# A change to a kernel

A Trainium2 kernel in Tile. Each change is traced through the code before it is run; then its result is given, and at the end why.

## The inputs

From the reference program:

~~~python
D_MODEL = 1024
BATCH = 1
SEQ = 512
DEPTH = 1
LRU_WIDTH = 1024
LRU_BLOCKS = 16
LRU_BLOCK_W = LRU_WIDTH // LRU_BLOCKS
CONV_WIDTH = 4
LRU_C = 8.0
HEAD_DIM = 64
N_Q_HEADS = 16
N_KV_HEADS = 4
Q_PER_KV = N_Q_HEADS // N_KV_HEADS
ATTN_WIDTH = N_Q_HEADS * HEAD_DIM
KV_WIDTH = N_KV_HEADS * HEAD_DIM
WINDOW = 128
BLOCK = 128
ROPE_THETA = 10000.0
D_FF = 2816
MACARON_SCALE = 0.5
NORM_EPS = 1e-6
MASK_VALUE = -1e30
IN_WIDTH = 2 * LRU_WIDTH + ATTN_WIDTH + 2 * KV_WIDTH + 2 * D_MODEL
IN_SPLITS = (
    LRU_WIDTH,
    2 * LRU_WIDTH,
    2 * LRU_WIDTH + ATTN_WIDTH,
    2 * LRU_WIDTH + ATTN_WIDTH + KV_WIDTH,
    2 * LRU_WIDTH + ATTN_WIDTH + 2 * KV_WIDTH,
    2 * LRU_WIDTH + ATTN_WIDTH + 2 * KV_WIDTH + D_MODEL,
)
kernel_name = "hybrid_rglru_swa_sink_macaron_block"
_drawn_inputs = setup_inputs
def setup_inputs(seed: int = 0) -> dict:
    key = jax.random.key(seed)
    ks = jax.random.split(key, 24)
    def nrm(k, shape, scale):
        return jax.random.normal(k, shape, jnp.float32) * scale
    def gain(k, shape):
        return 1.0 + 0.05 * jax.random.normal(k, shape, jnp.float32)
    u = jax.random.uniform(ks[13], (DEPTH, LRU_WIDTH), jnp.float32, minval=0.9, maxval=0.999)
    a0 = u ** (1.0 / LRU_C)
    lam = jnp.log(a0) - jnp.log1p(-a0)
    return {
        "x": nrm(ks[0], (BATCH, SEQ, D_MODEL), 1.0),
        "ffn1_pre_g": gain(ks[1], (DEPTH, D_MODEL)),
        "ffn1_w_gu": nrm(ks[2], (DEPTH, D_MODEL, 2 * D_FF), D_MODEL ** -0.5),
        "ffn1_w_down": nrm(ks[3], (DEPTH, D_FF, D_MODEL), D_FF ** -0.5),
        "ffn1_post_g": gain(ks[4], (DEPTH, D_MODEL)),
        "mix_pre_g": gain(ks[5], (DEPTH, D_MODEL)),
        "w_in": nrm(ks[6], (DEPTH, D_MODEL, IN_WIDTH), D_MODEL ** -0.5),
        "conv_w": nrm(ks[7], (DEPTH, CONV_WIDTH, LRU_WIDTH), CONV_WIDTH ** -0.5),
        "conv_b": nrm(ks[8], (DEPTH, LRU_WIDTH), 0.01),
        "lru_w_a": nrm(ks[9], (DEPTH, LRU_BLOCKS, LRU_BLOCK_W, LRU_BLOCK_W), LRU_BLOCK_W ** -0.5),
        "lru_b_a": nrm(ks[10], (DEPTH, LRU_WIDTH), 0.01),
        "lru_w_x": nrm(ks[11], (DEPTH, LRU_BLOCKS, LRU_BLOCK_W, LRU_BLOCK_W), LRU_BLOCK_W ** -0.5),
        "lru_b_x": nrm(ks[12], (DEPTH, LRU_WIDTH), 0.01),
        "lru_lambda": lam,
        "attn_sinks": nrm(ks[14], (DEPTH, N_Q_HEADS), 0.5),
        "w_proj_lru": nrm(ks[15], (DEPTH, LRU_WIDTH, D_MODEL), LRU_WIDTH ** -0.5),
        "w_proj_attn": nrm(ks[16], (DEPTH, ATTN_WIDTH, D_MODEL), ATTN_WIDTH ** -0.5),
        "w_out": nrm(ks[17], (DEPTH, D_MODEL, D_MODEL), D_MODEL ** -0.5),
        "mix_post_g": gain(ks[18], (DEPTH, D_MODEL)),
        "ffn2_pre_g": gain(ks[19], (DEPTH, D_MODEL)),
        "ffn2_w_gu": nrm(ks[20], (DEPTH, D_MODEL, 2 * D_FF), D_MODEL ** -0.5),
        "ffn2_w_down": nrm(ks[21], (DEPTH, D_FF, D_MODEL), D_FF ** -0.5),
        "ffn2_post_g": gain(ks[22], (DEPTH, D_MODEL)),
    }
def setup_inputs(seed=0):
    import zlib
    import numpy as np
    out = dict(_drawn_inputs(seed))
    spreads = {}
    factors = {'lru_b_a': 32.715, 'lru_b_x': 22.541, 'attn_sinks': 4.726, 'ffn2_post_g': 3.575}
    for name, (base, spread) in spreads.items():
        noise = np.random.default_rng([zlib.crc32(name.encode()), seed]).standard_normal(out[name].shape)
        drawn = base * np.exp(spread * noise) if base else spread * noise
        out[name] = __import__('jax').numpy.asarray(drawn.astype(out[name].dtype))
    for name, factor in factors.items():
        out[name] = (out[name] * factor).astype(out[name].dtype)
    return out
~~~

## The kernel

This version passes the check below. Parts that the changes do not touch are left out, as marked.

~~~python
from contextlib import ExitStack
import concourse.bass as bass
import concourse.tile as tile
from concourse import mybir
from concourse.masks import make_identity
from concourse._compat import with_exitstack
F32 = mybir.dt.float32
F32R = mybir.dt.float32r
AF = mybir.ActivationFunctionType
ALU = mybir.AluOpType
AX = mybir.AxisListType
PSUM = bass.MemoryType.PSUM
DRAM = bass.MemoryType.DRAM
P = 128
LRU_LAG = (2, 2)
ATT_LAG = (3, 2)
WARM = 10
JSTD = {"f1": 6, "f2": 4}
FEATURE_LAG = {"b1": (7, 9, 7, 3), "b2": (1, 1, 5, 6)}
ATT_GATES = (2, 3, 4, 5, 6, 7)
T = 512
NT = T // P
D = 1024
KD = D // P
FF = 2816
KF = FF // P
KS = KF // 2
GROUPS = ((0, 4), (4, 4), (8, 4), (12, 4), (16, 3), (19, 3))
KHALVES = ((0, 1, 4), (2, 3, 5))
EPS = 1e-6
NH = 16
NKV = 4
HD = 64
SQRT_2_PI = 0.7978845608028654
GELU_C = 0.044715
@with_exitstack
def hybrid_block_kernel(ctx, tc, x, xt, g1, w_first, gains, gu1, gs1, dn1, w_x, w_gate, w_q, w_k, w_v, w_gl, w_ga, w_pl, w_pa,
                        w_o, gu2, gs2, dn2, vecs, bd, sinks, rope, mask, out):
    nc = tc.nc
    V, A, G, PE, SP = nc.vector, nc.scalar, nc.gpsimd, nc.tensor, nc.sync
    const = ctx.enter_context(tc.tile_pool(name="const", bufs=1))
    big = ctx.enter_context(tc.tile_pool(name="big", bufs=19))
    t4p = ctx.enter_context(tc.tile_pool(name="t4p", bufs=8))
    t2p = ctx.enter_context(tc.tile_pool(name="t2p", bufs=10))
    small = ctx.enter_context(tc.tile_pool(name="small", bufs=8))
    psum = ctx.enter_context(tc.tile_pool(name="psum", bufs=8, space=PSUM))
    dram = ctx.enter_context(tc.tile_pool(name="dram", bufs=1, space=DRAM))
    def bank(name):
        return psum.tile([P, 512], F32, name=name, tag="bank")
    def t4(name, dtype=F32):
        return t4p.tile([P, 1024], dtype, name=name, tag="t4")
    def t2(name, dtype=F32):
        return t2p.tile([P, 512], dtype, name=name, tag="t2")
    def b8(name, shape, dtype=F32):
        return big.tile(shape, dtype, name=name, tag="b8")
    def sm(name, n=1):
        return small.tile([P, n], F32, name=name, tag=f"sm{n}")
# ... lines 58 to 60 left out
    osums = dram.tile([P, 4, 4 * 512], F32, name="osums")
    osum = [osums[:, i, :] for i in range(4)]
    for gu, dn in ((gu1, dn1), (gu2, dn2)):
        worder += [gu[j, i] for j in range(gu.shape[0]) for i in range(2)]
        caps.append(len(worder))
        sums = [dram.tile([P, KS * 512], F32, name=f"wsum{len(wsum)}{i}") for i in range(4)]
        s1, s2, s3, s4 = sums
        wsum[len(wsum)] = (dn, sums)
        for w in (dn[0], dn[1], s4, s2, s1, s3, dn[3]):
            worder += [w[:, i:min(i + 1024, KS * 512)] for i in range(0, KS * 512, 1024)]
        if gu is gu1:
            worder += [w_x[c] for c in range(4)] + [w_k[i] for i in range(2)] + [w_v[i] for i in range(2)]
            worder += [w_x[c] for c in range(4, 8)] + [w_q[i] for i in range(4)]
            worder += [w_gate[c] for c in range(8)] + [w_q[i] for i in range(4, 8)]
            worder += [w[c] for c in range(8) for w in (w_gl, w_pl)]
            worder += [w[c] for c in range(8) for w in (w_ga, w_pa)]
            t1, t2_, t3, t4_ = osum
            for w in (w_o[0], w_o[1], t2_, t1, w_o[3], t3, t4_):
                worder += [w[:, i:i + 1024] for i in (0, 1024)]
    AHEAD = 2
    RAHEAD = [3]
    raws = []
    wready = []
    wdma = []
    wpos = [0]
    caps.append(len(worder))
    wcap = [caps[0]]
    def wload(upto):
        while len(raws) < min(upto, wcap[0]):
            n = len(raws)
            raw = t4(f"wraw{n}")[:, :worder[n].shape[-1]]
            wdma.append(SP.dma_start(raw, worder[n]))
            raws.append(raw)
    whi = []
    def wround(upto):
        while len(whi) < min(upto, wcap[0]):
            n = len(whi)
            wload(n + 1)
            w = b8(f"w{n}", [P, 2, 1024], F32R)[:, :, :worder[n].shape[-1]]
            A.copy(w[:, 0, :], raws[n])
            whi.append(w)
    def wsplit(upto, eng=V):
        while len(wready) < min(upto, wcap[0]):
            n = len(wready)
            wround(n + 1)
            w = whi[n]
            eng.tensor_tensor(out=w[:, 1, :], in0=raws[n], in1=w[:, 0, :].bitcast(F32),
                            op=ALU.subtract)
            wready.append((w[:, 0, :], w[:, 1, :]))
            wload(n + 1 + RAHEAD[0])
    def wget():
        i = wpos[0]
        wpos[0] += 1
        wsplit(i + 1 + AHEAD)
        return wready[i]
    def wnow():
        i = wpos[0]
        wpos[0] += 1
        wsplit(i + 1)
        return wready[i]
    live = []
    def run(gens):
        gens = list(gens)
        while gens:
            for gen in list(gens):
                n = next(gen, -1)
                if n is None:
                    continue
                gens.remove(gen)
                if n > 0:
                    live.append([gen, n])
    def start(gen):
        run([gen])
    def tick():
        for item in list(live):
            item[1] -= 1
            if item[1] <= 0:
                n = next(item[0], None)
                if n is None:
                    live.remove(item)
                else:
                    item[1] = n
    def mm3(o, ah, al, bh, bl, start, stop, reopen=False):
        PE.matmul(o, lhsT=ah, rhs=bh, start=start, stop=False, skip_group_check=reopen)
        PE.matmul(o, lhsT=ah, rhs=bl, start=False, stop=False, skip_group_check=reopen)
        PE.matmul(o, lhsT=al, rhs=bh, start=False, stop=stop, skip_group_check=reopen)
    def gain_pair(i, n, name):
        t = b8(name, [P, 2, D])
        for j in range(n):
            (SP if name == "g_pre1" else A).dma_start(t[:, j, :], gains[i + j].partition_broadcast(P))
        return t[:, 0, :], t[:, 1, :]
    xv = x.rearrange("(t p) d -> t p d", p=P)
    ov = out.rearrange("(t p) d -> t p d", p=P)
    warm = t2("warm", F32R)
    V.memset(warm.bitcast(F32), 0.0)
    wtab = sm("wtab")
    A.activation(wtab, warm.bitcast(F32)[:, :1], AF.Tanh)
    wb = bank("warm")
    for i in range(WARM):
        PE.matmul(wb, lhsT=warm[:, :P], rhs=warm, start=i == 0, stop=i == WARM - 1)
    g1v = const.tile([P, KD], F32, name="g1v")
# ... lines 162 to 165 left out
    for k in range(KD):
        xk, wk = xs[k // 4][:, k % 4, :], wf[k // 4][:, k % 4, :]
        SP.dma_start(xk, xt[k])
        SP.dma_start(wk, w_first[k])
        first_in.append((xk, wk))
    xin = []
    for t in range(NT):
        wload(min(t + 1, RAHEAD[0]))
        xin.append(t4(f"x_{t}"))
        SP.dma_start(xin[t], xv[t])
    ident = const.tile([P, P], F32, name="ident")
    make_identity(nc, ident)
    ones = t2("ones", F32R)[:, :P]
    G.memset(ones.bitcast(F32), 1.0)
    mhalf = const.tile([P, 1], F32, name="mhalf")
    G.memset(mhalf, -0.5)
    def rstd(ms, name):
        r = sm(name)
        G.tensor_tensor(out=r, in0=ms, in1=mhalf, op=ALU.pow)
        return r
    def new_u(name):
        return [[b8(f"{name}{p}{i}", [P, 4, T], F32R) for i in range(2)] for p in "hl"]
    def at(u, part, k, tok):
        return u[part][k // 4][:, k % 4, tok]
    def to_features(un, t, u, name, raw=None):
        keep = []
        for half in range(2):
            b = bank(f"{name}tp{t}{half}")
            for i in range(4):
                k = 4 * half + i
                PE.transpose(out=b[:, i * P:(i + 1) * P], in_=un[:, k * P:(k + 1) * P], identity=ident)
            bv = b.rearrange("p (k t) -> p k t", k=4)
            ts_ = slice(t * P, (t + 1) * P)
            uh, ul = u[0][half][:, :, ts_], u[1][half][:, :, ts_]
            A.copy(uh, bv)
            V.tensor_tensor(out=ul, in0=bv, in1=uh.bitcast(F32), op=ALU.subtract)
            if raw is not None:
                keep.append((raw[half][:, :, ts_], bv))
        for z, bv in keep:
            A.copy(z, bv)
    def feat_chunk(b, w, u, tok):
        wh, wl = w
        for k in range(KD):
            ks = slice(k * P, (k + 1) * P)
            mm3(b[:, tok], wh[:, ks], wl[:, ks], at(u, 0, k, tok), at(u, 1, k, tok), k == 0, k == KD - 1)
    ALL = slice(0, T)
    HALVES = (slice(0, T // 2), slice(T // 2, T))
    def first_four(u, name, done):
        first = []
        for i in range(4):
            first.append((wget(), bank(f"{name}{i}")))
        for tok in HALVES:
            for i, (w, b) in enumerate(first):
                feat_chunk(b, w, u, tok)
                tick()
                if tok is HALVES[1]:
                    done(i, b)
    def first_six(u, name, done, early):
        first = []
        for i in range(6):
            first.append((wnow(), bank(f"{name}{i}")))
            if i < 5:
                wsplit(wpos[0] + 1)
            feat_chunk(first[i][1], first[i][0], u, HALVES[0])
            tick()
        for i, (w, b) in enumerate(first):
            if i == 2:
                early()
            if i >= 4:
                wsplit(wpos[0] + i - 3)
            feat_chunk(b, w, u, HALVES[1])
            tick()
            done(i, b)
    def split_chunk(p, ph, pl, i):
        A.copy(ph[:, i, :], p[:, i, :])
        V.tensor_tensor(out=pl[:, i, :], in0=p[:, i, :], in1=ph[:, i, :].bitcast(F32), op=ALU.subtract)
    def gate_up(u, name, first, fast, then, rs=None, j0=2):
        ps = []
        def slot(j):
            g = j // 4 if j < 16 else 4 + (j >= 19)
            if g == len(ps):
                ps.append(b8(f"{name}p{g}", [P, GROUPS[g][1], T]))
            return ps[g][:, j - GROUPS[g][0], :]
        def tail(j, bg, bu):
            dst = slot(j)
            s = t2(f"{name}s{j}")
            if rs is not None:
                gs, us = t2(f"{name}gs{j}"), t2(f"{name}us{j}")
                V.tensor_tensor(out=gs, in0=bg, in1=rs(), op=ALU.mult)
                V.tensor_tensor(out=us, in0=bu, in1=rs(), op=ALU.mult)
                bg, bu = gs, us
            A.activation(s, bg, AF.Tanh, scale=0.5)
            V.scalar_tensor_tensor(out=s, in0=s, scalar=1.0, in1=bg, op0=ALU.add, op1=ALU.mult)
            V.scalar_tensor_tensor(out=dst, in0=s, scalar=0.5, in1=bu, op0=ALU.mult, op1=ALU.mult)
        bs = []
        def done(i, b):
            bs.append(b)
            if i % 2 == 1:
                tail(i // 2, bs[i - 1], b)
        run = paired(fast, name, slot, then(ps))
        loads = []
        def early():
            if not loads:
                loads.append(next(run))
        first(u, f"{name}f", done, early)
        for j in range(j0, JSTD[name]):
# ... lines 272 to 281 left out
            tail(j, *bb)
        while live:
            tick()
        for _ in run:
            pass
    def paired(fast, name, slot, then):
# ... lines 288 to 291 left out
        def load(k):
            if k < n:
                st[k]["L"], st[k]["R"] = (t4(f"{name}{z}{k}").rearrange("p (a b) -> p a b", a=2) for z in "LR")
                for i, z in ((1, "L"), (0, "R")):
                    SP.dma_start(st[k][z].rearrange("p a b -> p (a b)"), src[k, i])
        def sums(k):
            d = st[k]
            L, R = d["L"], d["R"]
            d["M"] = M = t4(f"{name}M{k}").rearrange("p (a b) -> p a b", a=2)
            d["N"] = N = t2(f"{name}N{k}")
            for o, a, b in ((M[:, 1], R[:, 1], L[:, 0]), (L[:, 0], L[:, 0], L[:, 1]), (M[:, 0], R[:, 1], L[:, 0]),
                            (N, R[:, 0], M[:, 0])):
                V.tensor_tensor(out=o, in0=a, in1=b, op=ALU.add)
        def parts(k, w):
            d = st[k]
            raw = d["RMLN"[w - 1]]
            if w == 4:
                d["W4"] = t4(f"{name}W4{k}", F32R).rearrange("p (s b) -> p s b", s=2)
            else:
                d[f"W{w}"] = b8(f"{name}W{w}{k}", [P, 2, 2, 512], F32R)
            t = d[f"W{w}"]
            A.copy(t[:, 0], raw)
            V.tensor_tensor(out=t[:, 1], in0=raw, in1=t[:, 0].bitcast(F32), op=ALU.subtract)
        def product(i, k, start):
            d = st[k]
            o = d[" XYXQXXQ"[i]][:, lo_]
            w, slot = {1: (1, 1), 2: (1, 0), 3: (4, None), 4: (3, 1), 5: (3, 0), 6: (2, 0), 7: (2, 1)}[i]
            t = d[f"W{w}"]
            wh, wl = (t[:, 0], t[:, 1]) if slot is None else (t[:, 0, slot], t[:, 1, slot])
            bh, bl = mv[i]
            for k4 in range(4):
                ks = slice(k4 * P, (k4 + 1) * P)
                mm3(o, wh[:, ks], wl[:, ks], bh[:, k4, :], bl[:, k4, :], start and k4 == 0, k4 == 3, True)
        def snap(k, key):
            d = st[k]
            if key == "s1":
                d["sn"] = t2(f"{name}sn{k}")
                d["s1"], d["s2"] = d["sn"][:, lo_], d["sn"][:, hi_]
            if key == "sW":
                d["sW"] = t2(f"{name}sw{k}")[:, lo_]
            A.copy(d[key], d["X"][:, lo_])
        def add(k, key):
            d = st[k]
            if key == 11:
                d["a"], d["b"] = t2(f"{name}ca{k}"), t2(f"{name}cb{k}")
                V.tensor_tensor(out=d["a"][:, lo_], in0=d["Y"][:, lo_], in1=d["s1"], op=ALU.add)
            elif key == 22:
                V.tensor_tensor(out=d["b"][:, hi_], in0=d["Q"][:, lo_], in1=d["sW"], op=ALU.add)
            else:
                V.tensor_tensor(out=d["b"][:, lo_], in0=d["Q"][:, lo_], in1=d["s2"], op=ALU.add)
# ... lines 342 to 361 left out
        sums(0)
        parts(0, 1)
        parts(0, 2)
        yield
        dn, (s1, s2, s3, s4) = wsum[0 if name == "f1" else 1]
        plan = ((s1, dn[2], dn[3]), (s3, dn[0], dn[2]), (s2, dn[0], s1), (s4, dn[1], s2))
        cuts = [slice(i, min(i + 2048, KS * 512)) for i in range(0, KS * 512, 2048)]
        plan = [(o[:, c], a[:, c], b[:, c]) for o, a, b in plan for c in cuts]
        def presum(k):
            if k < len(plan):
                SP.dma_start(plan[k][0], plan[k][1])
            if 0 <= k - 2 < len(plan):
                G.dma_start(plan[k - 2][0], plan[k - 2][2], accum_op=ALU.add)
        def period(k):
            c, o, d = k < n, k - 1, k + 1
            if k == n - 1:
                wcap[0] = caps[caps.index(wcap[0]) + 1]
                wload(wpos[0] + RAHEAD[0])
            if k >= 2:
                add(k - 2, 21)
                finish(k - 2)
            if d < n:
                sums(d)
                parts(d, 1)
            if c:
                st[k]["X"], st[k]["Y"], st[k]["Q"] = (bank(f"{name}{z}{k}") for z in "XYQ")
# ... lines 388 to 397 left out
            if k == n - 1:
                wsplit(wpos[0] + AHEAD)
                next(then)
            if k == n:
                next(then)
            if c:
                product(6, k, False)
                product(7, k, True)
                if d < n:
                    parts(d, 2)
                snap(k, "s2")
            if o >= 0:
                product(3, o, False)
                product(4, o, False)
            if c:
                parts(k, 3)
                parts(k, 4)
            if k == n - 1:
                next(then)
                wsplit(wpos[0] + AHEAD + 1)
            load(k + 3)
            presum(k)
        with tc.manual_schedule():
            for k in range(n + 1):
                period(k)
            add(n - 1, 21)
            finish(n - 1)
    def boundary(src, dst, g_post, g_pre, u, scale, name, raw=None, then=None, unit=1.0):
        rhs = []
        def residual():
            t = len(rhs)
            if t < NT:
                rh = b8(f"{name}rh{t}", [P, 2, D])
                A.dma_start(rh[:, 0, :], src[t])
                rhs.append(rh)
        cols = (slice(0, 512), slice(512, 1024))
        sq, parts, late = {}, {}, {}
        def half(t, i, z, sign=1.0, o=None, wait=False):
            if t not in sq:
                sq[t], parts[t], late[t] = sm(f"{name}ps{t}", 2), [None, None], []
                wait = wait or i == 1
            else:
                wait = True
            if o is None:
                while len(rhs) <= t:
                    residual()
                o = rhs[t][:, 1, cols[i]]
            A.activation(t4(f"{name}sq{t}{i}")[:, :512], z, AF.Square, scale=unit / 32.0, accum_out=sq[t][:, i:i + 1])
            parts[t][i] = o
            def gain():
                V.scalar_tensor_tensor(out=o, in0=z, scalar=sign * scale * unit, in1=g_post[:, cols[i]],
                                       op0=ALU.mult, op1=ALU.mult)
            if wait:
                late[t].append(gain)
            else:
                gain()
        def inverse(ms, z):
            me = sm(f"{name}{z}e")
            V.tensor_scalar(out=me, in0=ms[:, 0:1], scalar1=ms[:, 1:2], scalar2=EPS, op0=ALU.add, op1=ALU.add)
            return rstd(me, f"{name}{z}r")
        def epilogue(t):
            while len(rhs) < min(t + 2, NT):
                residual()
            res, h = rhs[t][:, 0, :], rhs[t][:, 1, :]
            r = inverse(sq[t], f"p{t}")
            for gain in late[t]:
                gain()
            yield
            if g_pre is not None:
                ms, un = sm(f"{name}ms{t}", 2), t4(f"{name}un{t}")
            for i in range(2):
                V.scalar_tensor_tensor(out=h[:, cols[i]], in0=parts[t][i], scalar=r, in1=res[:, cols[i]],
                                       op0=ALU.mult, op1=ALU.add)
                if g_pre is None:
                    (SP if i == 0 else A).dma_start(dst[t][:, cols[i]], h[:, cols[i]])
                else:
                    A.activation(un[:, cols[i]], h[:, cols[i]], AF.Square, scale=1.0 / 32.0, accum_out=ms[:, i:i + 1])
            if g_pre is None:
                return
            A.dma_start(dst[t], h)
            yield
            r = inverse(ms, f"n{t}")
            yield
            for i in range(2):
                V.scalar_tensor_tensor(out=un[:, cols[i]], in0=h[:, cols[i]], scalar=r, in1=g_pre[:, cols[i]],
                                       op0=ALU.mult, op1=ALU.mult)
            yield FEATURE_LAG[name][t]
            to_features(un, t, u, f"{name}n", raw)
            if then is not None and t == NT - 1:
                start(then())
        return half, epilogue, residual
    def down(ps, name):
        lo_, hi_ = slice(0, 256), slice(256, 512)
        groups = range(3)
        def raw(h, tok, g):
            return ps[KHALVES[h][g]][:, :, tok]
        def B11(g):
            return raw(0, hi_, g)
        def B12(g):
            return raw(0, lo_, g)
        def B21(g):
            return raw(1, hi_, g)
        def B22(g):
            return raw(1, lo_, g)
        T2 = [None] * 3
        ops = {}
        def op(i, g, z, sign=1.0):
            m = z.shape[1]
            o = b8(f"{name}y{i}{g}", [P, 2, 4, 256], F32R)[:, :, :m, :]
            ops[i, g] = o
            if sign == 1.0:
                A.copy(o[:, 0], z)
                V.tensor_tensor(out=o[:, 1], in0=z, in1=o[:, 0].bitcast(F32), op=ALU.subtract)
            else:
                A.activation(o[:, 0], z, AF.Copy, scale=sign)
                V.scalar_tensor_tensor(out=o[:, 1], in0=z, scalar=sign, in1=o[:, 0].bitcast(F32), op0=ALU.mult,
                                       op1=ALU.subtract)
        def tsum(o, a, b, f):
            V.tensor_tensor(out=o, in0=a, in1=b, op=f)
        def t2sum(g):
            T2[g] = t4(f"{name}T2{g}").rearrange("p (k t) -> p k t", k=4)[:, :GROUPS[KHALVES[1][g]][1], :]
            tsum(T2[g], B22(g), B11(g), ALU.add)
        def each(*fs):
            return [lambda f=f, g=g: f(g) for g in groups for f in fs]
        o2, o4 = each(lambda g: op(2, g, B21(g))), each(lambda g: op(4, g, B21(g)))
        prep = {
            1: [None, None, o2[0], o2[1], None, o2[2]],
            2: each(lambda g: op(3, g, B22(g)), lambda g: tsum(B11(g), B11(g), B12(g), ALU.subtract)),
            3: each(t2sum, lambda g: op(6, g, T2[g], -1.0)),
            6: each(lambda g: op(5, g, B11(g)), lambda g: tsum(B12(g), B22(g), B12(g), ALU.subtract)),
            5: each(lambda g: op(7, g, B12(g)), lambda g: tsum(B21(g), T2[g], B21(g), ALU.subtract)),
            7: [o4[0], None, o4[1], None, o4[2], None],
        }
# ... lines 531 to 535 left out
        X, Y, Q = ([bank(f"{name}{z}{t}") for t in range(2)] for z in "XYQ")
        dst = {1: X, 2: Y, 3: Q, 4: X, 5: Q, 6: X, 7: X}
        sn = {}
        def unit(i, c, w, tiles):
            g, m = min(c // 4, 2), c % 4
            y = ops[i, g]
            n = c % 2 * 512
            for t in tiles:
                ts_ = slice(t * P, (t + 1) * P)
                first = c == 0 and i in (1, 2, 3)
                mm3(dst[i][t], y[:, 0, m, ts_], y[:, 1, m, ts_], w[0][:, n:n + 512], w[1][:, n:n + 512], first,
                    c == KS - 1, True)
        def snap(key, z):
            sn[key] = [t2(f"{name}{key}{t}") for t in range(2)]
            for t in range(2):
                A.copy(sn[key][t], z[t])
        def plus(key, z):
            for t in range(2):
                V.tensor_tensor(out=sn[key][t], in0=z[t], in1=sn[key][t], op=ALU.add)
        def piece(i, c):
            w = wget()
            f = prep[i][c // 2]
            if f is not None:
                f()
            for cc in range(c, min(c + 2, KS)):
                unit(i, cc, w, range(2))
            tick()
        piece(1, 0)
        half, epilogue, residual = yield
        with tc.manual_schedule():
            for i in (1, 2, 3, 6, 5, 7):
                for c in range(2 * (i == 1), KS if i < 7 else KS - 3, 2):
# ... lines 568 to 613 left out
        yield
    def moving(raw, name, mv):
        lo_, hi_ = slice(0, 256), slice(256, 512)
        t = [t4(f"{name}ts{i}").rearrange("p (k t) -> p k t", k=4) for i in range(2)]
        a, b = raw
        def split(i, z, sign=1.0):
            o = b8(f"{name}m{i}", [P, 2, 4, 256], F32R)
            mv[i] = o[:, 0], o[:, 1]
            A.activation(o[:, 0], z, AF.Copy, scale=sign)
            V.scalar_tensor_tensor(out=o[:, 1], in0=z, scalar=sign, in1=o[:, 0].bitcast(F32), op0=ALU.mult,
                                   op1=ALU.subtract)
        V.tensor_tensor(out=t[0], in0=a[:, :, lo_], in1=a[:, :, hi_], op=ALU.subtract)
        V.tensor_tensor(out=t[1], in0=b[:, :, hi_], in1=t[0], op=ALU.add)
# ... lines 627 to 629 left out
        V.tensor_tensor(out=t3, in0=b[:, :, hi_], in1=a[:, :, hi_], op=ALU.subtract)
# ... lines 631 to 633 left out
        V.tensor_tensor(out=t[1], in0=t[1], in1=b[:, :, lo_], op=ALU.subtract)
        split(4, t[1])
    def blocks(u, mv):
        lo_, hi_ = slice(0, 256), slice(256, 512)
        for i, half, tok in ((1, 0, lo_), (2, 1, lo_), (3, 1, hi_)):
            mv[i] = u[0][half][:, :, tok], u[1][half][:, :, tok]
        return mv
# ... lines 641 to 665 left out
    def scaled():
        lo_, hi_ = slice(0, 256), slice(256, 512)
        def block(i, half, tok):
            o, z = b8(f"u1m{i}", [P, 2, 4, 256], F32R), xs[half][:, :, tok]
            mv1[i] = o[:, 0], o[:, 1]
            A.copy(o[:, 0], z)
            V.tensor_tensor(out=o[:, 1], in0=z, in1=o[:, 0].bitcast(F32), op=ALU.subtract)
# ... lines 673 to 703 left out
    def begin(store, *a):
        def then(ps):
            store.append(down(ps, *a))
            return store[0]
        return then
# ... lines 709 to 712 left out
    hs = [dram.tile([P, D], F32, name=f"h_spill{t}") for t in range(NT)]
    dn_run[0].send(boundary(xv, hs, g_post, g_pre, u2, 0.5, "b1"))
    vec = const.tile([P, 8, KD], F32, name="vec")
    sink = const.tile([P, NH], F32, name="sink")
    cs = t4("cs").rearrange("p (i t) -> p i t", i=2)
    msk = const.tile([P, 2 * P], F32, name="msk")
# ... lines 719 to 723 left out
    hb = const.tile([P, 2, KD], F32, name="hb")
    V.tensor_scalar_mul(hb, vec[:, 5:7, :], 0.5)
    lam = vec[:, 7, :]
    sp = const.tile([P, KD], F32, name="sp")
    z = const.tile([P, KD], F32, name="z")
    q2 = const.tile([P, KD], F32, name="q2")
    A.activation(z, lam, AF.Abs)
    A.activation(z, z, AF.Exp, scale=-1.0)
    V.tensor_scalar_add(q2, z, 2.0)
    V.reciprocal(q2, q2)
    V.tensor_tensor(out=z, in0=z, in1=q2, op=ALU.mult)
    V.tensor_tensor(out=q2, in0=z, in1=z, op=ALU.mult)
    V.tensor_scalar_mul(sp, q2, 1.0 / 17.0)
    for d in range(15, 1, -2):
        V.scalar_tensor_tensor(out=sp, in0=sp, scalar=1.0 / d, in1=q2, op0=ALU.add, op1=ALU.mult)
    V.scalar_tensor_tensor(out=sp, in0=sp, scalar=1.0, in1=z, op0=ALU.add, op1=ALU.mult)
    V.tensor_scalar(out=z, in0=lam, scalar1=-1.0, scalar2=0.0, op0=ALU.mult, op1=ALU.max)
    V.scalar_tensor_tensor(out=sp, in0=sp, scalar=2.0, in1=z, op0=ALU.mult, op1=ALU.add)
    nsp = const.tile([P, KD], F32, name="nsp")
# ... lines 743 to 751 left out
        A.activation(xc, b, AF.Identity, scale=vec[:, 3, c:c + 1], bias=vec[:, 4, c:c + 1])
# ... lines 753 to 757 left out
        V.tensor_tensor(out=xl, in0=xc, in1=xh.bitcast(F32), op=ALU.subtract)
# ... lines 759 to 770 left out
        A.activation(tr, br, AF.Tanh, scale=0.5, bias=hb[:, 0, c:c + 1])
        ti = bx4[:, i, :]
        A.activation(ti, bi, AF.Tanh, scale=0.5, bias=hb[:, 1, c:c + 1])
        V.scalar_tensor_tensor(out=ti, in0=ti, scalar=1.0, in1=xc, op0=ALU.add, op1=ALU.mult)
        A.activation(a4[:, i, :], tr, AF.Exp, scale=nsp[:, c:c + 1], bias=nsp[:, c:c + 1])
        A.activation(tr, tr, AF.Tanh, scale=nsp[:, c:c + 1], bias=nsp[:, c:c + 1])
        A.activation(m4[:, i, :], a4[:, i, :], AF.Square)
        V.scalar_tensor_tensor(out=m4[:, i, :], in0=m4[:, i, :], scalar=1.0, in1=tr, op0=ALU.add, op1=ALU.mult)
# ... lines 779 to 782 left out
        A.activation(m4, m4, AF.Sqrt, scale=-0.25)
# ... lines 784 to 789 left out
    def x_group(gi):
# ... lines 791 to 793 left out
        if gi == 0:
            first_four(u2, "x", lambda c, b: start(lru_chunk(c, b, a4, m4, bx4, c == cr[-1])))
        else:
            for c in cr:
                w = wget()
# ... lines 799 to 802 left out
    def v_group():
        ws = [wget() for _ in range(2)]
        for t in range(NT):
# ... lines 806 to 813 left out
            if t % 2 == 1:
                vv = b.rearrange("p (t g e) -> p t g e", t=2, e=HD)
                for i in range(2):
                    dst = vt[:, t - 1 + i]
                    A.copy(dst[:, :, 0, :], vv[:, i])
                    V.tensor_tensor(out=dst[:, :, 1, :], in0=vv[:, i], in1=dst[:, :, 0, :].bitcast(F32),
                                    op=ALU.subtract)
                tick()
    def rope_pair(name, unit=lambda: None):
        bs = []
        for i in range(2):
# ... lines 825 to 834 left out
        G.tensor_tensor(out=m[0], in0=m[0], in1=m[3], op=ALU.subtract)
        G.tensor_tensor(out=m[2], in0=m[2], in1=m[1], op=ALU.add)
        st = b8(f"{name}st", [P, 4, T], F32R)
        for i, z in enumerate((m[0], m[2])):
            hi, lo = (st[:, 2 * i, :], st[:, 2 * i + 1, :]) if name == "kk" else (st[:, i, :], st[:, 2 + i, :])
            A.copy(hi, z)
            V.tensor_tensor(out=lo, in0=z, in1=hi.bitcast(F32), op=ALU.subtract)
        return st.bitcast(F32)
    def k_pair(kp):
        st = rope_pair("kk")
        yield 1
        dr = dram.tile([P, 4, T], F32, name="k_halves")
        SP.dma_start(dr, st)
        yield 1
        src = dr.rearrange("(i g p) (r s) t -> i r p g (s t)", i=2, g=2, r=2)
        for i in range(2):
            for r in range(4):
                SP.dma_start(kp[i][32 * r:32 * r + 32].rearrange("p g s t -> p g (s t)").bitcast(F32), src[i, r % 2])
    def q_pair(m, unit=lambda: None):
        st = rope_pair(f"q{m}", unit)
        yield 1
        dr = dram.tile([P, 4, T], F32, name=f"q_halves{m}")
        SP.dma_start(dr, st)
        yield 1
        qt = b8(f"qt{m}", [P, 4, T], F32R)
        src = dr.rearrange("(i p) r t -> r p i t", i=4)
        for r in range(4):
            SP.dma_start(qt[32 * r:32 * r + 32].bitcast(F32), src[r])
        qts[m] = qt
    def attend(g, n, kp, vt, y):
        nm = f"at{g}{n}"
        nk = 1 if n == 0 else 2
        W = nk * P
        keys = slice((n - nk + 1) * P, (n + 1) * P)
        s = t4(f"{nm}s")[:, :4 * W].rearrange("p (h w) -> p h w", h=4)
        mk = msk[:, 2 * P - W:].rearrange("p (o w) -> p o w", o=1).broadcast_to([P, 2, W])
        for half in range(2):
            b = bank(f"{nm}b{half}")
            for i in range(2):
                q = qts[g][:, 2 * half + i, n * P:(n + 1) * P]
                o = b[:, i * W:(i + 1) * W]
                for sgn in range(2):
                    PE.matmul(o, lhsT=q, rhs=kp[g // 2][:, g % 2, sgn, keys], start=sgn == 0, stop=sgn == 1)
            V.scalar_tensor_tensor(out=s[:, 2 * half:2 * half + 2, :],
                                   in0=b[:, :2 * W].rearrange("p (h w) -> p h w", h=2), scalar=HD ** -0.5, in1=mk,
                                   op0=ALU.mult, op1=ALU.add)
        sk = sink[:, 4 * g:4 * g + 4]
        mx = sm(f"{nm}m", 4)
        V.reduce_max(mx, s, axis=AX.X)
        V.tensor_tensor(out=mx, in0=mx, in1=sk, op=ALU.max)
        es = sm(f"{nm}e", 4)
        V.tensor_tensor(out=es, in0=sk, in1=mx, op=ALU.subtract)
        V.tensor_scalar_mul(mx, mx, -1.0)
        ss = sm(f"{nm}ss", 4)
        for j in range(4):
            A.activation(s[:, j, :], s[:, j, :], AF.Exp, bias=mx[:, j:j + 1], accum_out=ss[:, j:j + 1])
        A.activation(es, es, AF.Exp)
        V.tensor_tensor(out=ss, in0=ss, in1=es, op=ALU.add)
        V.reciprocal(ss, ss)
        G.tensor_tensor(out=s, in0=s, in1=ss.rearrange("p (h o) -> p h o", o=1).broadcast_to([P, 4, W]), op=ALU.mult)
        yield ATT_LAG[0]
        pt = []
        for kb in range(nk):
            b = bank(f"{nm}t{kb}")
            for j in range(4):
                PE.transpose(out=b[:, j * P:(j + 1) * P], in_=s[:, j, kb * P:(kb + 1) * P], identity=ident)
            ph, pl = t2(f"{nm}ph{kb}", F32R), t2(f"{nm}pl{kb}", F32R)
            A.copy(ph, b)
            V.tensor_tensor(out=pl, in0=b, in1=ph.bitcast(F32), op=ALU.subtract)
            pt.append((ph, pl))
        yield ATT_LAG[1]
        o = bank(f"{nm}o")
        for kb in range(nk):
            v = vt[:, n - nk + 1 + kb, g].rearrange("p s e -> p (s e)")
            for i in range(2):
                PE.matmul(o, lhsT=v, rhs=pt[kb][i], start=kb + i == 0, stop=kb + i == nk)
        r = g % 2
        own, oth = slice(HD * r, HD * r + HD), slice(HD * (1 - r), HD * (1 - r) + HD)
        tmp = t2(f"{nm}c")
        A.copy(tmp[own, :], o[oth, :])
        V.tensor_tensor(out=y[own, :, n * P:(n + 1) * P], in0=o[own, :].rearrange("p (h q) -> p h q", h=4),
                        in1=tmp[own, :].rearrange("p (h q) -> p h q", h=4), op=ALU.add)
    yl = []
    def gate_chunk(c):
        w = wget()
        b = bank(f"gt{c}")
        feat_chunk(b, w, u2, ALL)
        if c % 4 == 0:
            yl.append((b8(f"ylh{c}", [P, 4, T], F32R), b8(f"yll{c}", [P, 4, T], F32R)))
        p = t2(f"gp{c}")
        A.activation(p, b, AF.Square)
        V.scalar_tensor_tensor(out=p, in0=p, scalar=1.0 / GELU_C, in1=b, op0=ALU.add, op1=ALU.mult)
        A.activation(p, p, AF.Tanh, scale=SQRT_2_PI * GELU_C)
        V.scalar_tensor_tensor(out=p, in0=p, scalar=1.0, in1=b, op0=ALU.add, op1=ALU.mult)
        V.scalar_tensor_tensor(out=p, in0=p, scalar=0.5, in1=hl[c // 4][:, c % 4, :], op0=ALU.mult, op1=ALU.mult)
        yh, yo = yl[-1]
        A.copy(yh[:, c % 4, :], p)
        V.tensor_tensor(out=yo[:, c % 4, :], in0=p, in1=yh[:, c % 4, :].bitcast(F32), op=ALU.subtract)
        tick()
    def sig_gate(c, src, name):
        w = wget()
        b = bank(f"{name}g{c}")
        feat_chunk(b, w, u2, ALL)
        s = t2(f"{name}s{c}")
        A.activation(s, b, AF.Tanh, scale=0.5)
        tick()
        wh, wl = wget()
        b = bank(f"{name}p{c}")
        for k in range(KD):
            ks = slice(k * P, (k + 1) * P)
            sh, sl = src[k // 4]
            mm3(b, wh[:, ks], wl[:, ks], sh[:, k % 4, :], sl[:, k % 4, :], k == 0, k == KD - 1)
        tick()
        return s, b
    qts = {}
    x_group(0)
    kp = [b8(f"kp{i}", [P, 2, 2, T], F32R) for i in range(2)]
    vt = b8("vt", [P, NT, NKV, 2, HD], F32R)
    start(k_pair(kp))
    v_group()
    x_group(1)
    for m in range(2):
        start(q_pair(m))
    y0 = b8("ya0", [P, 4, T])
    todo = [(g, n) for n in range(NT) for g in range(2)]
    def next_attend(*a):
        if todo:
            g, n = todo.pop(0)
            start(attend(g, n, kp, vt, y0 if g < 2 else y1))
    oplan = ((0, 2, 0), (2, 3, 2), (1, 3, None), (3, 1, None))
    for c in range(KD):
        gate_chunk(c)
        if c % 2 == 0:
            o, a, _ = oplan[c // 2]
            with tc.issue_after(wdma[wpos[0]].ins):
                SP.dma_start(osum[o], w_o[a])
        if c in ATT_GATES:
            next_attend()
    start(q_pair(2, next_attend))
    start(q_pair(3))
    y1 = b8("ya1", [P, 4, T])
    ya = []
    def split_y(src, name):
        d = b8(f"{name}h", [P, 4, T], F32R), b8(f"{name}l", [P, 4, T], F32R)
        ya.append(d)
        for i in range(4):
            split_chunk(src, *d, i)
            yield 1
    m1 = []
    todo += [(g, n) for n in range(NT) for g in range(2, 4)]
    for c in range(KD):
        s, b = sig_gate(c, yl, "gl")
        if c % 4 == 0:
            m1.append(b8(f"m1{c}", [P, 4, T]))
        V.scalar_tensor_tensor(out=m1[-1][:, c % 4, :], in0=s, scalar=1.0, in1=b, op0=ALU.add, op1=ALU.mult)
        if c == 2:
            start(split_y(y0, "ya0"))
        if c % 2 == 0:
            o, _, b = oplan[c // 2]
            G.dma_start(osum[o], osum[c // 2 - 2] if b is None else w_o[b], accum_op=ALU.add)
        next_attend()
        if c % 2 == 1:
            next_attend()
    while live:
        tick()
    start(split_y(y1, "ya1"))
    while live:
        tick()
    mg = [b8(f"mg{i}", [P, 4, T]) for i in range(2)]
    lo_, hi_ = slice(0, 256), slice(256, 512)
    a11, a21, a12, a22 = (mg[i][:, :, tok] for i in range(2) for tok in (lo_, hi_))
    oop = {}
    def oop_new(i):
        oop[i] = b8(f"oy{i}", [P, 2, 4, 256], F32R)
        return oop[i]
    def oop_split(i, z, sign=1.0, ks=slice(0, 4)):
        o = oop[i] if i in oop else oop_new(i)
        if sign == 1.0:
            A.copy(o[:, 0, ks], z[:, ks])
            V.tensor_tensor(out=o[:, 1, ks], in0=z[:, ks], in1=o[:, 0, ks].bitcast(F32), op=ALU.subtract)
        else:
            A.activation(o[:, 0, ks], z[:, ks], AF.Copy, scale=sign)
            V.scalar_tensor_tensor(out=o[:, 1, ks], in0=z[:, ks], scalar=sign, in1=o[:, 0, ks].bitcast(F32),
                                   op0=ALU.mult, op1=ALU.subtract)
    def osum_tile(name, a, b, f, o=None):
        if o is None:
            o = t4(name).rearrange("p (k t) -> p k t", k=4)
        V.tensor_tensor(out=o, in0=a, in1=b, op=f)
        return o
    for c in range(KD):
        s, b = sig_gate(c, ya, "ga")
        V.scalar_tensor_tensor(out=s, in0=s, scalar=1.0, in1=b, op0=ALU.add, op1=ALU.mult)
        V.tensor_tensor(out=mg[c // 4][:, c % 4, :], in0=s, in1=m1[c // 4][:, c % 4, :], op=ALU.add)
        if c == 4:
            oop_split(1, a11)
        if c == 5:
            oop_split(7, osum_tile("os3", a11, a21, ALU.subtract))
            oop_split(2, a12, ks=slice(0, 2))
    g_post, g_pre = gain_pair(3, 2, "g_b2")
    hs2 = [dram.tile([P, D], F32, name=f"h2_spill{t}") for t in range(NT)]
    raw3, u3, mv3 = [], [], {}
    def token_out():
        X, Y, Q = ([bank(f"wo{z}{t}") for t in range(2)] for z in "XYQ")
        dst = {1: X, 2: Y, 6: X, 5: Q, 3: Q, 7: X, 4: X}
        half, epilogue, residual = boundary(hs, hs2, g_post, g_pre, u3, 1.0, "b2", raw3,
                                            lambda: moving(raw3, "u3", mv3), 0.5)
        def unit(i, k, w, tiles):
            y, n = oop[i], k % 2 * 512
            for t in tiles:
                ts_ = slice(t * P, (t + 1) * P)
                mm3(dst[i][t], y[:, 0, k, ts_], y[:, 1, k, ts_], w[0][:, n:n + 512], w[1][:, n:n + 512],
                    k == 0 and i in (1, 2, 5), k == 3, True)
        def product(i, *prep):
            for n in range(2):
                w = wget()
                if n < len(prep):
                    prep[n]()
                for k in (2 * n, 2 * n + 1):
                    unit(i, k, w, range(2))
        sn = {}
        def snap(key, z):
            sn[key] = [t2(f"wo{key}{t}") for t in range(2)]
            for t in range(2):
                A.copy(sn[key][t], z[t])
        def plus(key, z, t):
            V.tensor_tensor(out=sn[key][t], in0=z[t], in1=sn[key][t], op=ALU.add)
        S = {}
        def first_sums():
            oop_split(2, a12, ks=slice(2, 4))
            S[1] = osum_tile("os1", a22, a21, ALU.subtract)
        def next_sum():
            S[2] = osum_tile("os2", S[1], a11, ALU.add)
        def halves():
            for t in range(2):
                half(t, 0, sn["a"][t])
        product(1, first_sums, next_sum)
        snap("a", X)
        for _ in range(2):
            residual()
        product(2, lambda: oop_split(6, S[2], -1.0), lambda: osum_tile("os4", S[2], a12, ALU.subtract, S[2]))
        wround(wpos[0] + 3)
        for t in range(2):
            plus("a", Y, t)
        product(6, lambda: oop_split(5, S[1]), lambda: oop_split(3, S[2]))
        snap("u", X)
        product(5, halves, lambda: oop_split(4, a22))
        snap("q", Q)
        product(3, lambda: None, lambda: wsplit(wpos[0] + 4))
        for t in range(2):
            plus("u", Q, t)
            half(t, 1, sn["u"][t], -1.0)
        wround(wpos[0] + 6)
        u3.extend(new_u("u3"))
        raw3.extend(b8(f"u3r{i}", [P, 4, T]) for i in range(2))
        e = [epilogue(t) for t in range(NT)]
        for t in range(2):
            next(e[t])
        w = [wnow() for _ in range(2)]
        for t in range(2):
            for k in range(4):
                unit(7, k, w[k // 2], (t,))
            plus("q", X, t)
            half(2 + t, 1, sn["q"][t], -1.0, sn["q"][t], True)
            if t == 0:
                next(e[0])
                next(e[1])
        w = [wnow() for _ in range(2)]
        next(e[0])
        next(e[1])
        wsplit(wpos[0] + 1)
        next(e[0])
        next(e[1])
        wround(wpos[0] + 4)
        for k in range(4):
            unit(4, k, w[k // 2], (0,))
        half(2, 0, X[0])
        for n in range(2):
            for k in (2 * n, 2 * n + 1):
                unit(4, k, w[n], (1,))
            next(e[n], None)
        half(3, 0, X[1])
        wsplit(wpos[0] + 2)
        next(e[2])
        next(e[3])
        wsplit(wpos[0] + 3, G)
        next(e[2])
        next(e[3])
        wsplit(wpos[0] + 4)
        next(e[2])
        next(e[3])
        wsplit(wpos[0] + 5, G)
        for t in (2, 3):
            live.append([e[t], next(e[t])])
    dn_run = []
    with tc.manual_schedule():
        token_out()
        gate_up(u3, "f2", first_six, lambda: (gs2, blocks(u3, mv3)), begin(dn_run, "f2"), j0=3)
    g_post, _ = gain_pair(5, 1, "g_b3")
    dn_run[0].send(boundary(hs2, ov, g_post, None, None, 0.5, "b3"))
_VECS = ["conv_b", "lru_b_a", "lru_b_x", "lru_lambda"]
def _layout(inputs):
    import numpy as np
    c = np.ascontiguousarray
    f = {k: np.asarray(v)[0] for k, v in inputs.items()}
    a = {}
    a["x"] = c(f["x"])
    a["xt"] = c(f["x"].T.reshape(KD, P, T))
    a["g1"] = c(f["ffn1_pre_g"].reshape(KD, P).T)
    a["w_first"] = None
    a["gains"] = np.stack([f[n] for n in ("ffn1_pre_g", "ffn1_post_g", "mix_pre_g", "mix_post_g",
                                          "ffn2_pre_g", "ffn2_post_g")])
    def gu(w):
        return c(w.reshape(KD, P, 2, KF, P).transpose(3, 2, 1, 0, 4).reshape(KF, 2, P, D))
    def chunks(w):
        return c(w.reshape(KD, P, KD, P).transpose(2, 1, 0, 3).reshape(KD, P, D))
    a["w_first"] = c(f["ffn1_w_gu"].reshape(KD, P, 2, KF, P)[:, :, :, :2].transpose(0, 1, 3, 2, 4).reshape(KD, P, 512))
    def pairs_of(w, j):
        b = w.reshape(2, 4, P, 2, KF // 2, 2, P).transpose(4, 3, 5, 0, 2, 1, 6)[j // 2:].reshape(-1, 2, 2, P, 512)
        return c(np.stack([np.concatenate([b[:, 0, 1], b[:, 0, 0]], 2), np.concatenate([b[:, 1, 0], b[:, 1, 1]], 2)], 1))
    a["gu1"], a["gs1"] = gu(f["ffn1_w_gu"])[2:JSTD["f1"]], pairs_of(f["ffn1_w_gu"], JSTD["f1"])
    ks = [np.concatenate([np.arange(*(GROUPS[g][0], sum(GROUPS[g]))) for g in h]) for h in KHALVES]
    def down_blocks(w):
        w = w.reshape(KF, P, 2, 512)
        return c(np.stack([w[ks[j], :, i].transpose(1, 0, 2).reshape(P, KS * 512) for i in range(2) for j in range(2)]))
    a["dn1"] = down_blocks(f["ffn1_w_down"])
    w = f["w_in"]
    a["w_x"], a["w_gate"] = chunks(w[:, D:2 * D]), chunks(w[:, :D])
    half = HD // 2
    def pairs(w):
        return w.reshape(D, -1, 4, 2, half).transpose(0, 1, 3, 2, 4).reshape(D, -1)
    def chunks_of(w):
        n = w.shape[1] // P
        return c(w.reshape(KD, P, n, P).transpose(2, 1, 0, 3).reshape(n, P, D))
# ... lines 1168 to 1170 left out
    a["w_pl"] = chunks(f["w_proj_lru"])
    wa = f["w_proj_attn"].reshape(2, 2, 4, HD, D).transpose(0, 2, 1, 3, 4).reshape(D, D)
    a["w_pa"] = chunks(wa)
    w = f["w_out"].reshape(2, 4, P, 2, 512)
    a["w_o"] = c(np.stack([w[j, :, :, i].transpose(1, 0, 2).reshape(P, 2048) for i in range(2) for j in range(2)]))
    a["gu2"], a["gs2"] = gu(f["ffn2_w_gu"])[:JSTD["f2"]], pairs_of(f["ffn2_w_gu"], JSTD["f2"])
    a["dn2"] = down_blocks(f["ffn2_w_down"])
    vec = [f["conv_w"][i] for i in range(4)] + [f[n] for n in _VECS]
    a["vecs"] = c(np.stack(vec).reshape(8, KD, P).transpose(2, 0, 1))
    bd = np.zeros((2, 2, HD, KD, 2, HD), np.float32)
    wb = np.stack([f["lru_w_a"], f["lru_w_x"]]).reshape(2, KD, 2, HD, HD)
    for r in range(2):
        bd[:, r, :, :, r, :] = wb[:, :, r].transpose(0, 2, 1, 3)
    a["bd"] = bd.reshape(2, P, D)
    a["sinks"] = f["attn_sinks"]
    inv = (10000.0 ** (-np.arange(half) / half)).astype(np.float32)
    ang = np.arange(T, dtype=np.float32)[:, None] * inv[None, :]
    cs = np.stack([np.cos(ang), np.sin(ang)]).astype(np.float32).transpose(2, 0, 1)
    a["rope"] = c(np.tile(cs, (4, 1, 1)))
# ... lines 1190 to 1192 left out
_OUTS = [((1, 512, 1024), "float32")]
def kernel(**inputs):
# ... lines 1195 to 1201 left out
    for name, a in _layout(inputs).items():
        arrays[f"in_{name}_dram"] = a
        args.append(nc.dram_tensor(f"in_{name}_dram", a.shape, _mybir.dt.from_np(a.dtype), kind="ExternalInput").ap())
    shape, dtype = _OUTS[0]
    o = nc.dram_tensor("out_0_dram", shape, _mybir.dt.from_np(_np.dtype(dtype)), kind="ExternalOutput").ap()
# ... lines 1207 to 1212 left out
~~~

## The check

Each version is built for the chip and then run in the instruction-level simulator with its race detector on. The run must end, and the outputs must be finite and agree with the reference within bounds. A version can fail by a data race, a semaphore race, a deadlock, NaN or inf, wrong values, a read of memory that it has not written, or a refusal by the build. The simulator fills memory that was never written with NaN and refuses most reads of bytes that still belong to an earlier tile. Tile gives a tile its slot at its first write; tiles of one tag take their slots in the order in which the code first writes them, while other ready work may be reordered; a deadlock over slots is found when the kernel is built. The race detector takes semaphore waits and drains, with what follows from them, as order. Queue order serves between TensorE's matmuls and transposes, except in the row-tile case below; on another engine it does not order a compute instruction's write after an earlier compute instruction's read, whatever the distance. It also counts as data races, when nothing orders them, two engines on one PSUM bank and 32-partition quadrant, reads included; two matmuls from different row tiles of one tiling mode into one bank and quadrant; and two Pool instructions in which different Q7 cores both read or both write the same 16 partitions, the cores being counted from each operand's start partition. A wait on an engine's compute instruction covers its earlier compute instructions. Most reads of SBUF or PSUM bytes last written under another tensor's name are refused, padding included.

## Change 1, to the kernel above

~~~diff
--- before.py
+++ after.py
@@ -99,12 +99,12 @@
             w = b8(f"w{n}", [P, 2, 1024], F32R)[:, :, :worder[n].shape[-1]]
             A.copy(w[:, 0, :], raws[n])
             whi.append(w)
-    def wsplit(upto, eng=V):
+    def wsplit(upto):
         while len(wready) < min(upto, wcap[0]):
             n = len(wready)
             wround(n + 1)
             w = whi[n]
-            eng.tensor_tensor(out=w[:, 1, :], in0=raws[n], in1=w[:, 0, :].bitcast(F32),
+            V.tensor_tensor(out=w[:, 1, :], in0=raws[n], in1=w[:, 0, :].bitcast(F32),
                             op=ALU.subtract)
             wready.append((w[:, 0, :], w[:, 1, :]))
             wload(n + 1 + RAHEAD[0])
@@ -201,8 +201,7 @@
             V.tensor_tensor(out=ul, in0=bv, in1=uh.bitcast(F32), op=ALU.subtract)
             if raw is not None:
                 keep.append((raw[half][:, :, ts_], bv))
-        for z, bv in keep:
-            A.copy(z, bv)
+        return [lambda z=z, bv=bv: A.copy(z, bv) for z, bv in keep]
     def feat_chunk(b, w, u, tok):
         wh, wl = w
         for k in range(KD):
@@ -431,7 +430,7 @@
                 A.dma_start(rh[:, 0, :], src[t])
                 rhs.append(rh)
         cols = (slice(0, 512), slice(512, 1024))
-        sq, parts, late = {}, {}, {}
+        sq, parts, late, copies = {}, {}, {}, []
         def half(t, i, z, sign=1.0, o=None, wait=False):
             if t not in sq:
                 sq[t], parts[t], late[t] = sm(f"{name}ps{t}", 2), [None, None], []
@@ -482,9 +481,14 @@
                 V.scalar_tensor_tensor(out=un[:, cols[i]], in0=h[:, cols[i]], scalar=r, in1=g_pre[:, cols[i]],
                                        op0=ALU.mult, op1=ALU.mult)
             yield FEATURE_LAG[name][t]
-            to_features(un, t, u, f"{name}n", raw)
+            copies.extend(to_features(un, t, u, f"{name}n", raw))
             if then is not None and t == NT - 1:
+                for f in copies:
+                    f()
                 start(then())
+            elif t == 1:
+                while copies:
+                    copies.pop(0)()
         return half, epilogue, residual
     def down(ps, name):
         lo_, hi_ = slice(0, 256), slice(256, 512)
@@ -867,7 +871,8 @@
         W = nk * P
         keys = slice((n - nk + 1) * P, (n + 1) * P)
         s = t4(f"{nm}s")[:, :4 * W].rearrange("p (h w) -> p h w", h=4)
-        mk = msk[:, 2 * P - W:].rearrange("p (o w) -> p o w", o=1).broadcast_to([P, 2, W])
+        sk = sink[:, 4 * g:4 * g + 4]
+        mx = sm(f"{nm}m", 4)
         for half in range(2):
             b = bank(f"{nm}b{half}")
             for i in range(2):
@@ -875,13 +880,11 @@
                 o = b[:, i * W:(i + 1) * W]
                 for sgn in range(2):
                     PE.matmul(o, lhsT=q, rhs=kp[g // 2][:, g % 2, sgn, keys], start=sgn == 0, stop=sgn == 1)
-            V.scalar_tensor_tensor(out=s[:, 2 * half:2 * half + 2, :],
-                                   in0=b[:, :2 * W].rearrange("p (h w) -> p h w", h=2), scalar=HD ** -0.5, in1=mk,
-                                   op0=ALU.mult, op1=ALU.add)
-        sk = sink[:, 4 * g:4 * g + 4]
-        mx = sm(f"{nm}m", 4)
-        V.reduce_max(mx, s, axis=AX.X)
-        V.tensor_tensor(out=mx, in0=mx, in1=sk, op=ALU.max)
+            for i in range(2):
+                j = 2 * half + i
+                V.tensor_tensor_reduce(out=s[:, j, :], in0=b[:, i * W:(i + 1) * W], in1=msk[:, 2 * P - W:],
+                                       scale=HD ** -0.5, scalar=sk[:, j:j + 1], op0=ALU.add, op1=ALU.max,
+                                       accum_out=mx[:, j:j + 1])
         es = sm(f"{nm}e", 4)
         V.tensor_tensor(out=es, in0=sk, in1=mx, op=ALU.subtract)
         V.tensor_scalar_mul(mx, mx, -1.0)
@@ -964,10 +967,6 @@
     oplan = ((0, 2, 0), (2, 3, 2), (1, 3, None), (3, 1, None))
     for c in range(KD):
         gate_chunk(c)
-        if c % 2 == 0:
-            o, a, _ = oplan[c // 2]
-            with tc.issue_after(wdma[wpos[0]].ins):
-                SP.dma_start(osum[o], w_o[a])
         if c in ATT_GATES:
             next_attend()
     start(q_pair(2, next_attend))
@@ -989,9 +988,9 @@
         V.scalar_tensor_tensor(out=m1[-1][:, c % 4, :], in0=s, scalar=1.0, in1=b, op0=ALU.add, op1=ALU.mult)
         if c == 2:
             start(split_y(y0, "ya0"))
-        if c % 2 == 0:
-            o, _, b = oplan[c // 2]
-            G.dma_start(osum[o], osum[c // 2 - 2] if b is None else w_o[b], accum_op=ALU.add)
+        if 2 <= c < 6:
+            with tc.issue_after(wdma[wpos[0]].ins):
+                SP.dma_start(osum[oplan[c - 2][0]], w_o[oplan[c - 2][1]])
         next_attend()
         if c % 2 == 1:
             next_attend()
@@ -1025,6 +1024,9 @@
         s, b = sig_gate(c, ya, "ga")
         V.scalar_tensor_tensor(out=s, in0=s, scalar=1.0, in1=b, op0=ALU.add, op1=ALU.mult)
         V.tensor_tensor(out=mg[c // 4][:, c % 4, :], in0=s, in1=m1[c // 4][:, c % 4, :], op=ALU.add)
+        if c % 2 == 0 and c < 6:
+            for o, _, b in (oplan[:2], oplan[2:3], oplan[3:])[c // 2]:
+                G.dma_start(osum[o], osum[2 * o - 2 - o // 3 * 3] if b is None else w_o[b], accum_op=ALU.add)
         if c == 4:
             oop_split(1, a11)
         if c == 5:
@@ -1116,15 +1118,16 @@
         wsplit(wpos[0] + 2)
         next(e[2])
         next(e[3])
-        wsplit(wpos[0] + 3, G)
+        wsplit(wpos[0] + 3)
         next(e[2])
         next(e[3])
         wsplit(wpos[0] + 4)
         next(e[2])
         next(e[3])
-        wsplit(wpos[0] + 5, G)
+        wround(wpos[0] + 5)
         for t in (2, 3):
             live.append([e[t], next(e[t])])
+            wsplit(wpos[0] + 5)
     dn_run = []
     with tc.manual_schedule():
         token_out()
~~~

### Trace

1. Hunks in order.
   - `wsplit` loses `eng`; the split of `w[:, 1, :]` is always on V (tag `b8`, reads `t4`).
   - `to_features` returns closures for `A.copy(z, bv)` instead of issuing them; they read PSUM tiles of tag `bank` and write `raw3`.
   - `boundary` gains `copies`, extended by each epilogue that reaches `to_features`; its closures are issued at `t == 1` and, where `then` is given, at `t == NT - 1`.
   - `attend`: scale, mask and max become four `V.tensor_tensor_reduce` writing `s[:, j, :]` and `mx[:, j:j + 1]`. `reduce_max`, the max with `sk` and `mk` go.
   - The four SP copies into `osum` move from the gate loop to the "gl" loop, c = 2..5.
   - The four accumulating G DMAs move to the "ga" loop, c = 0, 2, 4.
   - `token_out`: two G splits become V splits, the last is a `wround` plus one `wsplit` per trip.

2. `wsplit`. Are callers with a second argument left? The two printed ones, `wsplit(wpos[0] + 3, G)` and `wsplit(wpos[0] + 5, G)`, are both rewritten. VectorE subtracting two SBUF operands is what every other call issues. Closed.

3. `attend`. Who writes `mx` before `es` reads it? For j = 0..3 (half 0: 0, 1; half 1: 2, 3) each instruction writes `mx[:, j]`, so all four columns are written. `scalar=sk[:, j:j + 1]` seeds the max, so the sink is included as the removed `ALU.max` did. Values: where the mask is 0, score times `HD ** -0.5`, the same `s`. For n = 0, W = 128 and `msk[:, 128:]`; for n > 0, W = 256 and `msk[:, 0:]`; both are [P, W]. Only `in0` is in PSUM, which meets the Trainium skill's PSUM page: a VectorE instruction may take at most one tensor input from PSUM. The output is fp32 in SBUF. Whether the builder takes a per-partition `scalar` here is not printed; the finding does not rest on it. Tag `sm4` still takes `mx`, `es`, `ss` in that order, and all three end before `yield ATT_LAG[0]`.

4. SP copies. For c = 2, 3, 4, 5 the index c − 2 gives osum[0] = w_o[2], osum[2] = w_o[3], osum[1] = w_o[3], osum[3] = w_o[1], the old assignments. `wdma[wpos[0]]` exists, since the preceding `wget` has loaded past that position.

5. Accumulates. At c = 0, `oplan[:2]`: osum[0] += w_o[0], osum[2] += w_o[2]. At c = 2, o = 1: the source index is 2 − 2 − 0 = 0, so osum[1] += osum[0], already summed. At c = 4, o = 3: 6 − 2 − 3 = 1, so osum[3] += osum[1]. The old source was `osum[c // 2 - 2]`, 0 then 1. Equal.

6. Can a weight load read `osum` before these writes? Let the "ga" loop start at weight B. It takes 16; w_o[0] and w_o[1] take B+16..19, `t2_` (osum[1]) B+20 and 21, `t1` B+22 and 23, `t4_` B+28 and 29. After c = 2 the last `wget` is B+5; with `AHEAD` 2 and `RAHEAD` 3 the loads end before B+11. After c = 4 they end before B+15. All `osum` reads follow in the code, so Tile's DRAM dependencies order them. Closed.

7. Deferred copies, "b1": the call passes no `raw`, so `keep` is empty and nothing is held. "b3" returns at `g_pre is None`. Only "b2" holds banks.

8. "b2", t = 0 and 1. The fifth `next` of e[0] and e[1] falls in the `for n in range(2)` that issues product 4 of tile 1. X[0] and X[1] are still live (their `gain` is late, until e[2] and e[3] start). Y and Q have had their last reads. Two banks from t = 0, held, plus two from t = 1 plus X give 6 of 8. At t = 1 all four copies are issued. This fits.

9. "b2", t = 2 and 3. After three `next` rounds, `live.append([e[t], next(e[t])])` stores the lags 5 and 6 from `FEATURE_LAG["b2"]`. X is released by then. The ticks come from `first_six`, which per trip does `bank(f"{name}{i}")`, `feat_chunk` on `HALVES[0]`, `tick()`. None of its banks is read until `done` in the second loop, so they accumulate.
   - Trip 0: one bank; lags 4 and 5.
   - Trip 4, fifth tick: banks f0..f4 live, five. e[2] runs `to_features`, taking two more: 7. Its closures go into `copies`; t = 2 meets neither `t == NT - 1` nor `t == 1`, so both banks remain unread by their copies.
   - Trip 5: `bank("f2f5")` is the eighth. Sixth tick: e[3] runs `to_features`, and `bank("b2ntp30")` is a ninth.

10. Can any of the eight be released before that ninth bank's first write? f0..f5 need their `HALVES[1]` matmuls, which read tokens 256..511 of `u3`; those include tile t = 3, written from this very ninth bank. So they cannot go. The two banks of t = 2 need their last readers, `for f in copies: f()`, which stands after the whole `to_features` of t = 3.

11. Does that order bind, as those copies are ready early? `token_out()` and `gate_up(...)` run inside `with tc.manual_schedule():`, which by its name keeps the written order. On the ACT queue the t = 3 `A.copy(uh, bv)` precedes the t = 2 raw copies, and the Trainium skill's PSUM page calls ScalarE's queue strict FIFO. That `A.copy(uh, bv)` waits for the t = 3 transpose, the transpose for a free bank, the free bank for a raw copy queued behind. The circle is closed. Before the change t = 2's copies came at the fifth tick, so t = 3 needed 6 + 2 = 8, exactly the pool.

12. `token_out` splits. `wround(wpos[0] + 5)` rounds what the following splits need; the split reads `whi` and `raws` already made. Nothing new is read unwritten.

13. Weighing. Index arithmetic, DRAM order and the maxima hold. The bank count, 6 + 2 + 2 = 10 against `bufs=8`, is the fault met first and occurs on any in-order schedule; only a scheduler that hoists the raw copies past earlier ACT work would escape it. The forecast is a deadlock over PSUM slots, found at the build.

Verdict before the run: it deadlocks (chance of passing: 17 in 100).

### Result

The version deadlocked.

~~~text
DeadlockException: Deadlock detected!
Tile b2ntp30_7590 (needed by I-7591, InstMatmult from kernel.py::196) is waiting for a slot of tag 'bank' of pool 'psum' (bufs=8); all of that tag's slots are held by b2ntp20_7551, b2ntp21_7558, f2f0_7423, f2f1_7448, f2f2_7473, f2f3_7498, f2f4_7523, f2f5_7565.
If the tiles on a line above must be live at the same time, raise bufs= for their tag or give some of them another tag.
  line 1211, in kernel: with _tile.TileContext(nc, schedule_with_timeline_sim=True) as tc:
~~~

## Trying a fix

Steps 9 to 11 found this. `b2ntp30` is the ninth bank against `bufs=8`: `f2f0` to `f2f5` need token tile 3, while `b2ntp20` and `b2ntp21` await closures queued behind it. The repair must issue the copies of t = 2 before t = 3 transposes.

~~~diff
--- before.py
+++ after.py
@@ -487,5 +487,5 @@
                     f()
                 start(then())
-            elif t == 1:
+            elif t > 0:
                 while copies:
                     copies.pop(0)()
~~~

At t = 2 the two raw copies now follow at once, so both banks can be released without anything from t = 3. The peak is then six `f2f` banks plus `b2ntp30` and `b2ntp31`, exactly 8. Tile 0 still defers its copies to t = 1, at 6 banks. The remaining risk is a fault that the deadlock hid: values or races in `tensor_tensor_reduce` or the moved DMAs, whose code otherwise traces cleanly. Chance of passing: 87 in 100.

The patched version passed the check.

The run confirms the build and check of the patched version, which was not run on a chip. The patch cures the fault: the bank that t = 3 waited for no longer depends on a copy issued after it. It gives up the deferral of tile 2's raw copies; only tile 0's copies still wait, until t = 1. The `tensor_tensor_reduce` lines and the moved DMAs passed as part of the whole, and no run tested them alone.

## Why change 1 failed

The rule is slot arithmetic from the code: a slot of `bank` is free only after its tile's last reader, and here that reader stood behind work that itself needed a slot. The message confirms it. Before the change, `to_features` issued its raw copies before it returned, so no tile's banks stayed held into the next tile's transposes.

On a chip. The build stops while the instructions are being ordered, so no program exists and nothing reaches a chip.

The trace in hindsight. The forecast was right. Steps 9 to 11 decided it, and they hold.

Step 11 rested partly on a guess, that `manual_schedule` "by its name keeps the written order". Step 13 left open a scheduler that hoists the raw copies; the result shows that this did not happen. Step 3 left open whether the builder takes a per-partition `scalar` in `tensor_tensor_reduce`; the patched version keeps those lines and passes, so it does. It also keeps the source index of step 5 as the change wrote it.

To carry over. When a change postpones the last read of a PSUM tile past a later generator step, count the slots of its tag tick by tick up to that step, and check whether any holder can be freed without the tile that is waiting.
